# A change to a kernel

A Trainium2 kernel in Tile. Each change is traced through the code before it is run; then its result is given, and at the end why.

## The inputs

From the reference program:

~~~python
D_MODEL = 1024
BATCH = 1
SEQ = 256
DEPTH = 1
N_BRANCH = 4
BRANCH_WIDTH = 512
RWKV_HEADS = 8
RWKV_HEAD_DIM = BRANCH_WIDTH // RWKV_HEADS
RWKV_DECAY_RANK = 64
RWKV_ICL_RANK = 64
RWKV_VALUE_RANK = 32
RWKV_GATE_RANK = 128
RWKV_LNX_EPS = 64e-5
HGRN_HEADS = 4
HGRN_HEAD_DIM = BRANCH_WIDTH // HGRN_HEADS
MLSTM_HEADS = 4
MLSTM_HEAD_DIM = BRANCH_WIDTH // MLSTM_HEADS
CHUNK = 64
LRU_BLOCKS = 8
LRU_BLOCK_DIM = BRANCH_WIDTH // LRU_BLOCKS
LRU_C = 8.0
CONV_WIDTH = 4
N_EXPERTS = 32
TOP_K = 4
D_EXPERT = 1024
SWIGLU_LIMIT = 7.0
SWIGLU_ALPHA = 1.702
EXPERT_BLOCK = 128
D_PLE = 256
LN_EPS = 1e-5
NORM_EPS = 1e-6
DEEPNORM_ALPHA = (2 * DEPTH) ** 0.25
DEEPNORM_BETA = (8 * DEPTH) ** -0.25
RWKV_SPLITS = (BRANCH_WIDTH, BRANCH_WIDTH, BRANCH_WIDTH, RWKV_DECAY_RANK, RWKV_ICL_RANK, RWKV_GATE_RANK)
RWKV_COLS = 3 * BRANCH_WIDTH + RWKV_DECAY_RANK + RWKV_ICL_RANK + RWKV_GATE_RANK
HGRN_COLS = 4 * BRANCH_WIDTH
MLSTM_COLS = 4 * BRANCH_WIDTH + 2 * MLSTM_HEADS
~~~

The reference program's inputs, by name, type and shape:

~~~text
x: float32 [1, 256, 1024]
p: float32 [1, 1, 256, 256]
w_in_first: float32 [1024, 11016]
w_in_rest: float32 [0, 1024, 11048]
rwkv_mu: float32 [1, 1792]
rwkv_w0: float32 [1, 512]
rwkv_w2: float32 [1, 64, 512]
rwkv_a0: float32 [1, 512]
rwkv_a2: float32 [1, 64, 512]
rwkv_v0: float32 [0, 512]
rwkv_v2: float32 [0, 32, 512]
rwkv_g2: float32 [1, 128, 512]
rwkv_k_k: float32 [1, 512]
rwkv_k_a: float32 [1, 512]
rwkv_r_k: float32 [1, 8, 64]
rwkv_lnx_g: float32 [1, 512]
rwkv_lnx_b: float32 [1, 512]
hgrn_lower_bounds: float32 [1, 512]
hgrn_norm_w: float32 [1, 512]
mlstm_conv_w: float32 [1, 4, 1024]
mlstm_conv_b: float32 [1, 1024]
mlstm_i_bias: float32 [1, 4]
mlstm_f_bias: float32 [1, 4]
mlstm_norm_w: float32 [1, 512]
lru_conv_w: float32 [1, 4, 512]
lru_conv_b: float32 [1, 512]
lru_wx: float32 [1, 8, 64, 64]
lru_bx: float32 [1, 8, 64]
lru_wa: float32 [1, 8, 64, 64]
lru_ba: float32 [1, 8, 64]
lru_lambda: float32 [1, 512]
w_branch: float32 [1, 4, 512, 1024]
w_out: float32 [1, 1024, 1024]
ln1_g: float32 [1, 1024]
ln1_b: float32 [1, 1024]
router_w: float32 [1, 1024, 32]
router_b: float32 [1, 32]
expert_w_gu: float32 [1, 32, 1024, 2048]
expert_b_gu: float32 [1, 32, 2048]
expert_w_down: float32 [1, 32, 1024, 1024]
expert_b_down: float32 [1, 32, 1024]
ple_gate_w: float32 [1, 1024, 1024]
ple_proj_w: float32 [1, 256, 1024]
ln2_g: float32 [1, 1024]
ln2_b: float32 [1, 1024]
~~~

## The kernel

This version passes the check below. Parts that the changes do not touch are left out, as marked.

~~~python
import math
from contextlib import ExitStack
import numpy as np
import concourse.bass as bass
import concourse.tile as tile
from concourse import mybir
from concourse._compat import with_exitstack
F32 = mybir.dt.float32
F32R = mybir.dt.float32r
I32 = mybir.dt.int32
U32 = mybir.dt.uint32
AF = mybir.ActivationFunctionType
ALU = mybir.AluOpType
AX = mybir.AxisListType
PSUM = bass.MemoryType.PSUM
D = 1024
T = 256
# ... lines 18 to 34 left out
    out += cols("hf", H0 + 512) + cols("hq", H0) + rows("hi", H0 + 1024) + rows("hg", H0 + 1536)
    out += [("mif0", [(M0 + 2048, 4), (None, 28), (M0 + 2052, 4)], (0, KT))]
    out += cols("mq", M0) + cols("mk", M0 + 512) + rows("mv", M0 + 1024) + rows("mo", M0 + 1536)
    out += cols("lx", L0) + cols("lg", L0 + 512)
    for n in range(4):
        out += cols("g%d" % n, G0 + n * D, D)
    return out
BLOCKS = _blocks()
BLK = {}
_o = 0
for _n, _c, _k in BLOCKS:
    BLK[_n] = (_o, sum(c for _, c in _c), _k[1] - _k[0])
    _o += BLK[_n][1] * BLK[_n][2]
WTOT = _o
PCN = [("mu", 14), ("w0", 4), ("a0", 4), ("kk", 4), ("ka", 4), ("rk", 4), ("hlb", 4), ("mcw", 32), ("mcb", 8),
       ("lcw", 16), ("lcb", 4), ("lbx", 4), ("lba", 4), ("lam", 4), ("ib", 1), ("fb", 1), ("l1g", 8), ("l1b", 8), ("rb", 1), ("hnw", 4), ("mnw", 4),
       ("lnxg", 4), ("lnxb", 4)]
PC = {}
_o = 0
for _n, _c in PCN:
    PC[_n] = _o
    _o += _c
NPC = _o
RW = {}
_o = 0
for _n, _c in [("ln2g", 1024), ("ln2b", 1024)]:
    RW[_n] = (_o, _c)
    _o += _c
# ... lines 63 to 74 stand in the diff
    p = np.arange(128)
    def put(name, v):
# ... lines 77 to 86 stand in the diff
    half = (p // 32) % 2
    put("eye32", np.arange(32)[None, :, None] == half[:, None, None] + 2 * np.arange(16)[None, None, :])
    sel = np.zeros((128, 4, 128))
    for h in range(4):
        sel[h, h] = -1.0
    put("sel", sel)
    put("sel3", p[:, None] % 32 == np.arange(32)[None, :])
    put("tri", p[:, None] <= p[None, :])
    lv = np.zeros((128, len(LEVELS), 64), np.int32)
    s, t = p[:, None] % 64, np.arange(64)[None, :]
    for i, b in enumerate(LEVELS):
        lv[:, i] = (s // b % 2 == 0) & (t // b == s // b + 1) if b else s == t
    return c, lv.reshape(128, -1)
AGE = 13
class Arena:
    G, B = 32, 2048 // 32
    def __init__(self, t, cols):
        self.t, self.n = t, cols // self.G
        self.used = np.zeros(self.n, bool)
        self.freed = np.zeros(self.n, np.int64)
        self.now, self.live, self.peak, self.tight, self.low = 1, {}, 0, False, False
    def get(self, shape, dt=F32):
        n = int(np.prod(shape[1:]))
        g = -(-n // self.G)
        if g > self.n:
            return None
        w = np.lib.stride_tricks.sliding_window_view(np.where(self.used, 1 << 60, self.freed), g).max(axis=1)
        if not self.tight:
            edge = np.flatnonzero(np.diff(np.concatenate([[True], self.used, [True]]).astype(int)))
            for a, b in edge.reshape(-1, 2):
                w[a:max(a, b - g + 1)] = [(b - a - g if v < self.now - AGE else v + (1 << 30)) for v in w[a:max(a, b - g + 1)]]
        if self.tight:
            B = self.B
            if g >= B:
                w = np.where(np.arange(len(w)) % B, 1 << 60, w)
            else:
                whole = np.repeat(~self.used[:self.n // B * B].reshape(-1, B).any(axis=1), B)
                whole = np.append(whole, np.zeros(self.n - len(whole), bool))
                w = w + np.where(np.lib.stride_tricks.sliding_window_view(whole, g).any(axis=1), 1 << 40, 0)
        if self.low:
            w = np.where(w < 1 << 60, w >> 40 << 40, w) + np.arange(len(w))
        o = int(np.argmin(w))
        if w[o] >= 1 << 60:
            return None
        self.used[o:o + g] = True
# ... lines 132 to 140 left out
    def blocks(self):
        return int((~self.used[:self.n // self.B * self.B].reshape(-1, self.B).any(axis=1)).sum())
# ... lines 143 to 167 left out
def hybrid_kernel(ctx: ExitStack, tc: tile.TileContext, xT, x, w_in, pc_d, rows_d, cn_d, lv_d, wa2, g2, lrub, w_br,
                  w_out, rw_d, w_gu, b_gu, w_dn, b_dn, pT, w_pg, w_pp, out, dbg=None):
    nc = tc.nc
    V, G, S, PE, SY = nc.vector, nc.gpsimd, nc.scalar, nc.tensor, nc.sync
# ... lines 172 to 174 left out
    more = []
    late, clock = [], [0]
    def al(shape, dt=F32):
        while True:
            for a in [ar] + [a for a, _ in more]:
                ap = a.get(shape, dt)
                if ap is not None:
                    return ap
            if not late:
                break
            release(late.pop(0)[1])
        t = sl.get(F32)
        more.append((Arena(t, 2048), t))
        return more[-1][0].get(shape, dt)
# ... lines 189 to 197 left out
    def fr(*aps):
        for ap in aps:
            release(ap)
    def fr_later(*aps):
        late.extend((clock[0] + LAG, ap) for ap in aps)
# ... lines 203 to 211 left out
    def bank():
        assert banks, "no bank"
        i = banks.pop(0)
        t = psp.tile([128, 512], F32, name="bank%d" % i, tag="bank%d" % i)
        bank_of[id(t)] = i, t
        return t
    def done_with(*ts):
        for t in ts:
            banks.append(bank_of.pop(id(t))[0])
    def flat(a):
        n = len(a.shape) - 1
        return a if n == 1 else a.rearrange({2: "p a b -> p (a b)", 3: "p a b c -> p (a b c)",
                                             4: "p a b c d -> p (a b c d)"}[n])
    def fetch(src, shape, dt=F32):
        t = al(shape, dt)
        SY.dma_start(flat(t) if len(src.shape) == 2 else t, src)
        return t
    def in_slot(t, shape):
        n = int(np.prod(shape[1:]))
# ... lines 231 to 241 left out
    def pump():
        while st["next"] < len(stream):
# ... lines 244 to 284 left out
            else:
                SY.dma_start(flat(ready[key]) if len(src.shape) == 2 else ready[key], src)
# ... lines 287 to 293 left out
    def split(src, lo_eng=None):
        n = int(np.prod(src.shape[1:]))
# ... lines 296 to 299 left out
        S.copy(hi, src)
# ... lines 301 to 303 left out
        PE.matmul(o, a[0], b[0], start=first, stop=False)
        PE.matmul(o, a[0], b[1], start=False, stop=False)
        PE.matmul(o, a[1], b[0], start=False, stop=last)
# ... lines 307 to 312 left out
    def z_unit(key, off, m, last, use, name, half=None, mate=None):
        v = {}
        def pre():
            wt = ready[key]
            if key == "xw0":
# ... lines 318 to 320 left out
                for k in range(0, KT, n):
                    kk = slice(k, k + n)
                    if not last:
                        S.copy(xh[:, kk], xin[:, kk])
                        V.tensor_sub(xl[:, kk], xin[:, kk], xh[:, kk])
                    S.copy(hi[:, kk], wt[:, kk, off:off + m])
# ... lines 327 to 356 left out
    def z_tok(name, use):
        v = {}
        for i in range(2):
            key = name + str(i)
            want_block(key)
            for k0 in (0, 2):
# ... lines 363 to 366 left out
                def mm(i=i, k0=k0, key=key):
# ... lines 368 to 370 left out
                    for k in range(2):
                        kk = 4 * i + k0 + k
                        for t in range(2):
                            tt = slice(t * 128, t * 128 + 128)
# ... lines 375 to 383 left out
    def C(name):
        o, n = CN[name]
        return lz["cn"][:, o:o + n] if o < KEPT else lz["cn2"][:, o - KEPT:o - KEPT + n]
# ... lines 387 to 390 left out
    def col3(a, w):
        return a.rearrange("p (c o) -> p c o", o=1).to_broadcast([128, a.shape[1], w])
# ... lines 393 to 407 left out
    def to_channels(n, ytok, gain, more=None):
        y = new_y(n)
        for c2 in range(2):
            p = [bank(), bank()]
            for c in range(2):
                for t in range(2):
                    o = (2 * c2 + c) * 128
                    PE.transpose(p[c][:, t * 128:t * 128 + 128], ytok[t][:, o:o + 128], C("ident"))
            if more is not None:
                yield from more(c2, p, y)
                continue
            for c in range(2):
                i = 2 * c2 + c
                S.activation(y[1][:, i], p[c][:, :T], AF.Copy, scale=P(gain, i))
# ... lines 422 to 427 left out
        if dbg is not None and name in dbg:
            for t in range(2):
                SY.dma_start(dbg[name][t * 128:t * 128 + 128], ys[t])
    def rsqrt(a):
        G.tensor_tensor(a, a, lz["half"].to_broadcast(list(a.shape)), op=ALU.pow)
    def head_norm(y, eps, width, mean):
# ... lines 434 to 436 left out
        if mean:
            V.tensor_reduce(sm[:, 0], yv, axis=AX.X, op=ALU.add)
            V.tensor_scalar_mul(sm[:, 0], sm[:, 0], 1.0 / width)
            V.tensor_sub(yv, yv, hb(sm[:, 0], width))
        y2 = al([128, 512])
        S.activation(y2, y, AF.Square)
        yield
        va = sm[:, 1]
        V.tensor_reduce(va, hv(y2, width), axis=AX.X, op=ALU.add)
        V.tensor_scalar(va, va, 1.0 / width, eps, op0=ALU.mult, op1=ALU.add)
        rsqrt(va)
        yield
        V.tensor_mul(yv, yv, hb(va, width))
        fr(sm, y2)
        yield
    Z = {}
    def dest(name):
        if name not in Z:
            Z[name] = b4()
        return Z[name]
    def shifted(z, i, o):
        m = P("mu", i)
        S.activation(o, z, AF.Copy, scale=Z["omu"][:, i:i + 1])
        V.scalar_tensor_tensor(o[:, 1:], z[:, :T - 1], m, o[:, 1:], op0=ALU.mult, op1=ALU.add)
    def use_xw(c, z):
        if c == 0:
            Z["omu"] = al([128, 14])
            V.tensor_scalar(Z["omu"], pcs("mu", 14), -1.0, 1.0, op0=ALU.mult, op1=ALU.add)
        Z["xw" + str(c)] = al([128, T])
        shifted(z, 12 + c, Z["xw" + str(c)])
    z_units("xw", 2, use_xw)
# ... lines 468 to 473 stand in the diff
        G.memset(smask[:, :, 0:1], 0.0)
        yield from until("xw1")
        xwa, xg = Z["xw0"], Z["xw1"]
        S.activation(xwa[:64], xwa[:64], AF.Tanh)
        S.activation(xg, xg, AF.Sigmoid)
        yield
        sw, av = b4(), b4()
        for c2 in range(2):
            p = [bank(), bank()]
            for c in (0, 1):
                cc = slice((2 * c2 + c) * 128, (2 * c2 + c) * 128 + 128)
                for q in range(2):
                    PE.matmul(p[q][:, c * T:c * T + T], lz["wa2"][64 * q:64 * q + 64, cc], xwa[64 * q:64 * q + 64],
                              start=True, stop=True)
            for q, (o, b0) in enumerate(((sw, "w0"), (av, "a0"))):
                for c in (0, 1):
                    S.activation(o[:, 2 * c2 + c], p[q][:, c * T:c * T + T], AF.Sigmoid, bias=P(b0, 2 * c2 + c))
            done_with(*p)
            yield
        fr(xwa, lz["wa2"])
        Lp, Lx = b4(), b4()
        for c in range(4):
            V.tensor_tensor_scan(Lp[:, c], flat(smask), sw[:, c], 0.0, op0=ALU.mult, op1=ALU.add)
        yield
        G.tensor_sub(Lx, Lp, sw)
        fr(sw, smask)
        ka1 = al([128, 4])
        G.tensor_scalar(ka1, pcs("ka", 4), -1.0, 1.0, op0=ALU.mult, op1=ALU.add)
        eL, eLx, emL = b4(), b4(), b4()
        S.activation(eL, Lp, AF.Exp, scale=-KAPPA)
        yield
        S.activation(emL, Lp, AF.Exp, scale=KAPPA)
        S.activation(eLx, Lx, AF.Exp, scale=-KAPPA)
        fr(Lp, Lx)
        yield from until("k3")
        zk = Z["k"]
        kk, sq, rn = b4(), b4(), b4()
        V.tensor_mul(kk, zk, PB("kk"))
        kp = b4()
        for c in range(4):
            S.activation(kp[:, c], av[:, c], AF.Identity, scale=P("ka", c), bias=ka1[:, c:c + 1])
        fr(ka1)
        yield
        G.tensor_mul(kp, kp, zk)
        S.activation(sq, kk, AF.Square)
        yield
# ... lines 520 to 526 stand in the diff
        yield
        BK_t = sl.get(F32)
        BK = in_slot(BK_t, [128, 4, 512]).rearrange("p c (n i s) -> p c n i s", n=4, i=2)
        AR_t = sl.get(F32)
        AR = in_slot(AR_t, [128, 4, 512]).rearrange("p c (n i s) -> p c n i s", n=4, i=2)
        def ch(t):
            return t.rearrange("p c (n s) -> p (c n) s", s=64)
        def pick(t, i):
            return t.rearrange("p c n i s -> p (c n) i s")[:, :, i, :]
        V.tensor_scalar_max(rn, rn, 1e-12)
        G.tensor_mul(pick(BK, 1), ch(kp), ch(emL))
        for c in range(8):
            q = slice(c % 2 * 128, c % 2 * 128 + 128)
            V.reciprocal(rn[:, c // 2, q], rn[:, c // 2, q])
            yield
        V.tensor_mul(kk, kk, rn)
        fr(rn)
        yield
        yield from until("r3")
        zr = Z["r"]
        V.tensor_mul(av, av, kk)
        G.tensor_mul(pick(AR, 1), ch(zr), ch(eL))
        V.tensor_mul(pick(BK, 0), ch(av), ch(emL))
        yield
        V.tensor_mul(pick(AR, 0), ch(kk), ch(eLx))
        eLc = al([128, 4, 4])
        G.tensor_copy(eLc, eL.rearrange("p c (n s) -> p c n s", s=64)[:, :, :, 63])
        fr(av, kk, zk, emL, eLx, eL)
        yield
        MA, MR = [[al([128, 2, 4, 64]) for c in range(4)] for i in range(2)]
        rmask = C("rmask").rearrange("p (o s) -> p o s", o=1).to_broadcast([128, 4, 128])
        hn = [m.rearrange("p h n s -> p (h n) s") for m in MA]
        nbd = dram.tile([2, 32, 32, 32], F32, name="nbd")
        G.tensor_mul(zr, zr, PB("rk"))
        G.tensor_mul(zr, zr, kp)
# ... lines 562 to 565 left out
                             hn[c][32 * d:32 * d + 32, :, 32 * d:32 * d + 32])
        for c in range(4):
            p = [bank(), bank()]
            for n in range(4):
                for j in range(2):
                    q = slice(64 * j, 64 * j + 64)
                    PE.matmul(p[j][:, n * 128:n * 128 + 128], flat(BK[q, c, n]), flat(AR[q, c, n]), start=True,
                              stop=True)
            for j in range(2):
                pj = p[j].rearrange("p (n s) -> p n s", n=4)
                for i, m in enumerate((MA, MR)):
                    s = slice(64 * i, 64 * i + 64)
                    V.tensor_mul(m[c][:, j], pj[:, :, s], rmask[:, :, s])
            done_with(*p)
            if c:
                nb_out(c - 1)
            yield
        nb_out(3)
        NB = al([128, 32, 32])
        for d in range(2):
            for half in range(2):
                q = (d * 2 + half) * 32
                SY.dma_start(NB[q:q + 32], nbd[d])
        X, prd = al([128, 32, 16]), al([128, 31, 16])
        G.tensor_copy(X, C("eye32").rearrange("p (a b) -> p a b", a=32))
        yield
        yield from until("v3")
        vp = Z["v"]
# ... lines 594 to 600 stand in the diff
        BKt_t = sl.get(F32)
        BKt = in_slot(BKt_t, [128, 4, 512])
        VS = []
        def token_major():
            for n in range(4):
                p = bank()
                for c in range(4):
                    PE.transpose(p[:, c * 128:c * 128 + 128], flat(BK[:, c, n]), C("ident"))
                S.copy(BKt[:, n], p)
                done_with(p)
                yield
                p = bank()
                for c in range(4):
                    if n:
                        PE.transpose(p[:, c * 128:c * 128 + 128], vp[:, c, 64 * n - 64:64 * n + 64], C("ident"))
                    else:
                        PE.matmul(p[64:128, c * 128:c * 128 + 128], vp[:, c, 0:64], C("ident"), start=True, stop=True)
                VS.append(al([128, 512]))
                S.copy(VS[n][64:128], p[64:128])
                done_with(p)
                yield
        tm = token_major()
        for i in range(31):
            m, a = 31 - i, i // 2 + 1
            G.tensor_mul(prd[:, :m, :a], NB[:, i, i + 1:].rearrange("p (t o) -> p t o", o=1).to_broadcast([128, m, a]),
                         X[:, i:i + 1, :a].to_broadcast([128, m, a]))
            G.tensor_sub(X[:, i + 1:, :a], X[:, i + 1:, :a], prd[:, :m, :a])
            if i % 3 == 2:
                next(tm, None)
                yield
        XT = al([128, 16, 32])
        G.tensor_copy(XT, X.rearrange("p i k -> p k i"))
        fr_later(NB, X, prd)
        for _ in tm:
            yield
        sl.free(BK_t)
        fr(vp)
        YT = al([64, 32, 64])
        XQ = al([64, 32, 32])
        X11, Q = XQ[0:32], XQ[32:64]
        G.memset(YT[32:64, :, 0:32], 0.0)
        xtd = dram.tile([2, 32, 16, 2, 32], F32, name="xtd")
        for d in range(2):
            for half in range(2):
                q = (d * 2 + half) * 32
                SY.dma_start(xtd[d, :, :, half], XT[q:q + 32])
# ... lines 647 to 658 stand in the diff
            yield
        V.transpose(X11, YT[0:32, :, 0:32])
        yield
        yield
        for i in range(2):
            p = bank()
            for b in range(16):
                PE.matmul(p[32:64, b * 32:b * 32 + 32], hn[2 * i + b // 8][0:32, b % 8, 32:64], X11[:, i * 16 + b],
                          start=True, stop=True)
            V.tensor_copy(Q[:, i * 16:i * 16 + 16], p[32:64].rearrange("p (b s) -> p b s", b=16))
            done_with(p)
        fr(*MA)
        yield
        for i in range(2):
            p = bank()
            for b in range(16):
                PE.matmul(p[0:32, b * 32:b * 32 + 32], Q[:, i * 16 + b], YT[32:64, i * 16 + b, 32:64],
                          start=True, stop=True)
            V.tensor_scalar_mul(YT[0:32, i * 16:i * 16 + 16, 32:64], p[0:32].rearrange("p (b s) -> p b s", b=16), -1.0)
            done_with(p)
# ... lines 679 to 685 stand in the diff
            fr(r0)
            yield from head_norm(y, 64e-5, 64, True)
            yA.append(y)
        def ungated(c2, p, y):
            cc = slice(2 * c2, 2 * c2 + 2)
            yc, pg = al([128, 2, T]), bank()
            for c in range(2):
                i = 2 * c2 + c
                S.activation(yc[:, c], p[c][:, :T], AF.Identity, scale=P("lnxg", i), bias=P("lnxb", i))
                PE.matmul(pg[:, c * T:c * T + T], lz["g2"][:, i * 128:i * 128 + 128], Z["xw1"], start=True, stop=True)
            done_with(*p)
            G.tensor_add(yc, yc, zr[:, cc])
            yield
            V.tensor_mul(yc, yc, pg.rearrange("p (c t) -> p c t", c=2))
            done_with(pg)
            S.copy(y[1][:, cc], yc)
            yield
            V.tensor_sub(y[2][:, cc], yc, y[1][:, cc])
            fr(yc)
        fin = None
        for n in range(4):
            rhs = VS[n][0:64]
            if n % 2 == 0:
                r0 = al([128, 512])
# ... lines 710 to 716 stand in the diff
            else:
                G.memset(r0[0:64], 0.0)
# ... lines 719 to 747 stand in the diff
            for h in range(8):
                PE.matmul(py[64 * (n % 2):64 * (n % 2) + 64, h * 64:h * 64 + 64], MR[h // 2][:, h % 2, n],
                          VS[n][:, h * 64:h * 64 + 64], start=True, stop=True)
            if n % 2:
                y = al([128, 512])
                S.copy(y, py)
                done_with(py)
                if n == 1:
                    fin = finish(0, y, r0)
                else:
                    for _ in fin:
                        yield
                    fin = finish(1, y, r0)
            if n == 2:
                next(fin, None)
            yield
            if fin is not None:
                next(fin, None)
        for _ in fin:
            yield
        sl.free(AR_t)
        sl.free(BKt_t)
        fr(state, YT, eLc, *MR, *VS)
        dump("yA", yA)
        yield from to_channels(0, yA, None, ungated)
        fr(zr, Z["xw1"], lz["g2"])
    z_units("hf", 4, lambda c, z: S.copy(dest("hf")[:, c], z))
    z_units("hq", 4, lambda c, z: S.copy(dest("hq")[:, c], z))
# ... lines 776 to 781 left out
    z_tok("hi", use_tok("hi", AF.Copy))
    z_tok("hg", use_tok("hg", AF.Copy))
    def hgrn():
# ... lines 785 to 797 left out
        S.activation(ta, ta, AF.Exp, scale=-1.0)
        S.activation(tb, zf, AF.Exp, scale=-1.0)
        yield
        G.tensor_scalar_min(tb, tb, 1e18)
        S.activation(ta, ta, AF.Ln, bias=1.0)
        V.scalar_tensor_tensor(hP, zf, 0.0, ta, op0=ALU.min, op1=ALU.subtract)
        yield
        for c in range(4):
            S.activation(tb[:, c], tb[:, c], AF.Ln, scale=lb[:, c:c + 1], bias=1.0)
        yield
        S.activation(hk, zf, AF.Sigmoid, scale=-1.0)
# ... lines 809 to 821 left out
        def prods(b, k, q):
            p = bank()
            for t in range(2):
                for h in range(4):
                    o = slice((t * 4 + h) * 64, (t * 4 + h) * 64 + 64)
                    for g in range(2):
                        gg = slice(t * 128 + g * 64, t * 128 + g * 64 + 64)
                        PE.matmul(p[64 * g:64 * g + 64, o], k[:, h, gg], q[:, h, gg], start=True, stop=True)
            i = LEVELS.index(b)
            V.copy_predicated(near, lz["lv"][:, i:i + 1, :].to_broadcast([128, 8, 64]), hv(p, 64))
# ... lines 832 to 835 left out
        while b <= 128:
# ... lines 837 to 841 left out
            if b < 128:
                n = 512 // b
                G.tensor_add(two(hS, 0), two(hS, 0), two(hP, 1)[:, :, b - 1:b].to_broadcast([128, n, b]))
                V.tensor_add(two(hP, 1), two(hP, 1), two(hP, 0)[:, :, b - 1:b].to_broadcast([128, n, b]))
# ... lines 846 to 861 left out
        for t in range(2):
            G.memset(att[t][64:128, :, 0:64], 0.0)
            S.copy(att[t][0:64, :, 64:128], p[64 * t:64 * t + 64, 0:256].rearrange("p (h c) -> p h c", h=4))
            for g in range(2):
                gg = slice(64 * g, 64 * g + 64)
# ... lines 867 to 871 left out
        S.copy(att[2], hv(p))
# ... lines 873 to 882 left out
        for t in range(2):
            p = bank()
            for h in range(4):
                o = p[:, h * 128:h * 128 + 128]
                cc = slice(h * 128, h * 128 + 128)
# ... lines 888 to 901 left out
    def conv(z, acc, w, nt, c, bias):
        S.activation(acc, z, AF.Identity, scale=P(w, 3 * nt + c), bias=P(bias, c))
# ... lines 904 to 914 left out
    def use_mv(t, z):
# ... lines 916 to 918 left out
        S.copy(Z["mv"][:, t, :, 0:128], hv(z))
    z_tok("mv", use_mv)
    z_tok("mo", use_tok("mo", AF.Sigmoid))
    def mlstm():
# ... lines 923 to 927 left out
        S.activation(lf4[32:36], lf4[32:36], AF.Exp, scale=-1.0)
        S.activation(lf4[32:36], lf4[32:36], AF.Ln, bias=1.0)
        V.scalar_tensor_tensor(lf4[32:36], i4[32:36], 0.0, lf4[32:36], op0=ALU.min, op1=ALU.subtract)
        S.copy(lf4[0:4], lf4[32:36])
        yield
        one4 = C("ones")[0:4, 0:1].to_broadcast([4, 256])
# ... lines 934 to 937 left out
        S.copy(R4[32:36], F4[0:4])
# ... lines 939 to 942 left out
        for t in range(2):
            PE.transpose(p[:, t * 36:t * 36 + 36], R4[:, t * 128:t * 128 + 128], C("ident")[0:36, 0:36])
        S.copy(gm, p[:, :72].rearrange("p (t r) -> p t r", t=2))
        done_with(p)
        S.activation(emt, gm[:, :, 32:36], AF.Exp, scale=-1.0)
        W0, W1 = b4(), al([128, 4, 128])
        for h2 in range(2):
            p = bank()
            for j in range(2):
                PE.matmul(p[:, j * T:j * T + T], C("sel")[0:4, (2 * h2 + j) * 128:(2 * h2 + j) * 128 + 128], G4[0:4],
# ... lines 953 to 962 left out
        tri = C("tri").rearrange("p (o t) -> p o t", o=1).to_broadcast([128, 4, 128])
# ... lines 964 to 978 left out
        for h2 in range(2):
# ... lines 980 to 983 left out
            hh = slice(2 * h2, 2 * h2 + 2)
# ... lines 985 to 991 left out
        V.scalar_tensor_tensor(W1, hv(p), SC, W1, op0=ALU.mult, op1=ALU.mult)
# ... lines 993 to 997 left out
        for t in range(2):
            p = [bank(), bank()]
            pv = [a[:, 0:258].rearrange("p (h v) -> p h v", h=2) for a in p]
            for h in range(4):
                o = pv[h // 2][:, h % 2]
# ... lines 1003 to 1008 left out
            for a in range(2):
                S.activation(den[:, 2 * a:2 * a + 2], pv[a][:, :, 128:129], AF.Abs)
            V.tensor_max(flat(den), flat(den), emt[:, t])
            V.reciprocal(den, den)
            for a in range(2):
                V.tensor_mul(hv(y)[:, 2 * a:2 * a + 2], pv[a][:, :, 0:128], den[:, 2 * a:2 * a + 2].to_broadcast([128, 2, 128]))
# ... lines 1015 to 1018 left out
            G.tensor_mul(y, y, mo[:, t])
            yC.append(y)
        fr(W0, W1, mv, mo, emt)
        yield
        dump("yC", yC)
        yield from to_channels(2, yC, "mnw")
    z_units("lx", 4, lambda c, z: conv(z, dest("lx")[:, c], "lcw", 4, c, "lcb"))
    z_units("lg", 4, lambda c, z: S.activation(dest("lg")[:, c], z, AF.Gelu_apprx_tanh))
    def lru():
        yield from until("hf0")
        lam = pcs("lam", 4)
        lt = [al([128, 4]) for i in range(4)]
        S.activation(lt[0], lam, AF.Abs)
        S.activation(lt[0], lt[0], AF.Exp, scale=-1.0)
        G.tensor_scalar_add(lt[1], lt[0], 2.0)
        V.reciprocal(lt[1], lt[1])
        G.tensor_mul(lt[0], lt[0], lt[1])
        G.tensor_mul(lt[1], lt[0], lt[0])
        G.memset(lt[2], 1.0 / 17)
        for k in range(15, 0, -2):
            G.tensor_mul(lt[2], lt[2], lt[1])
            G.tensor_scalar_add(lt[2], lt[2], 1.0 / k)
        G.tensor_mul(lt[2], lt[2], lt[0])
        G.tensor_scalar_mul(lt[2], lt[2], 2.0)
        G.tensor_scalar_min(lt[3], lam, 0.0)
        G.tensor_sub(lt[3], lt[3], lt[2])
        nla, nln = al([128, 4]), al([128, 4])
        G.tensor_scalar_mul(nla, lt[3], 8.0)
# ... lines 1047 to 1060 stand in the diff
            if c % 2:
                yield
        G.tensor_mul(gx, gx, xc)
        fr(lrub_s, xc)
        la, u1 = b4(), b4()
        for c in range(4):
            S.activation(u1[:, c], ga[:, c], AF.Tanh, scale=nln[:, c:c + 1])
        yield
        for c in range(4):
            S.activation(la[:, c], ga[:, c], AF.Exp, scale=nla[:, c:c + 1])
        yield
        V.tensor_scalar_add(ga, u1, 1.0)
        for c in range(8):
            q = slice(c % 2 * 128, c % 2 * 128 + 128)
            V.reciprocal(ga[:, c // 2, q], ga[:, c // 2, q])
            yield
        G.tensor_mul(u1, u1, ga)
        yield
        S.activation(u1, u1, AF.Sqrt, scale=2.0)
        yield
        G.memset(u1[:, :, 0:1], 1.0)
        V.tensor_mul(gx, gx, u1)
        fr(ga, u1)
        lh = b4()
        yield
        for c in range(4):
            V.tensor_tensor_scan(lh[:, c], la[:, c], gx[:, c], 0.0, op0=ALU.mult, op1=ALU.add)
        fr(la, gx, nla, nln)
# ... lines 1089 to 1093 left out
        S.copy(y[1], lh)
# ... lines 1095 to 1113 left out
    def branch_units(n, ds=range(4)):
        first, final = n == ORD[0], n == ORD[3]
        for d2 in ds:
            key = "b%d%d" % (n, d2 // 2)
            if d2 % 2 == 0:
                want(key, w_br[n, :, 2048 * (d2 // 2):2048 * (d2 // 2) + 2048], [128, 2, 1024])
# ... lines 1120 to 1124 left out
            def mm(d2=d2, v=v):
# ... lines 1126 to 1128 left out
                for j in range(2):
                    for c in range(4):
                        o = slice((j * 4 + c) * 128, (j * 4 + c) * 128 + 128)
                        mm3(p[:, j * T:j * T + T], (hi[:, o], lo[:, o]), (yh[:, c], yl[:, c]), c == 0, c == 3)
                sl.free(t)
            def post(d2=d2, v=v):
                pv = v["p"].rearrange("p (j t) -> p j t", j=2)
                dd = slice(2 * d2, 2 * d2 + 2)
# ... lines 1137 to 1139 left out
                if first:
                    V.tensor_mul(m, sg, pv)
                else:
                    V.tensor_mul(sg, sg, pv)
# ... lines 1144 to 1146 left out
                if final:
# ... lines 1148 to 1151 left out
                    S.copy(mh, m)
# ... lines 1153 to 1160 left out
    def out_units():
# ... lines 1162 to 1166 left out
        def mm(ds, parts, last):
            for t, o, n in parts:
                tt = slice(t * 128, t * 128 + 128)
# ... lines 1170 to 1180 left out
        for q in range(4):
            want("wo%d" % q, w_out[256 * q:256 * q + 256].rearrange("(k p) c -> p k c", p=128), [128, 2, 1024])
# ... lines 1183 to 1218 left out
    lz["pc"] = fetch(pc_d, [128, NPC])
    lz["half"] = al([128, 1])
    G.memset(lz["half"], -0.5)
    lz["wa2"] = fetch(wa2, [128, W])
    st["ahead"] = 3
    pump()
    lz["cn"] = fetch(cn_d[:, 0:KEPT], [128, KEPT])
    lz["cn2"] = fetch(cn_d[:, KEPT:NCN], [128, NCN - KEPT])
    lz["lv"] = fetch(lv_d, [128, len(LEVELS), 64], I32)
    lz["g2"] = fetch(g2, [128, W])
# ... lines 1229 to 1234 left out
    for u in range(-2, L + 1):
# ... lines 1236 to 1244 left out
        if u >= 1:
# ... lines 1246 to 1248 left out
            if units[u - 1][4] == LATE:
                ar.tight = ar.low = True
                st["ahead"], st["slots"] = 1 << 30, 4
                lz["x1"] = [fetch(x[t * 128:t * 128 + 128], [128, D]) for t in range(2)]
                lz["rsup"] = ohp.tile([128, 256], F32R, name="rsup", bufs=1)
                S.copy(lz["rsup"][:, 0:128], C("sup"))
                S.copy(lz["rsup"][:, 128:256], C("ones"))
                lz["rw"] = fetch(rw_d, [128, KT, NE])
                ar.low = False
            if units[u - 1][4] == "g0_7":
# ... lines 1259 to 1263 left out
                for j, src in enumerate((b_gu[:, 0:D], b_gu[:, D:2 * D], b_dn)):
                    SY.dma_start(lz["bias"][j * NE:j * NE + NE], src)
                lz["pT"] = fetch(pT, [128, 2, T])
# ... lines 1267 to 1292 left out
    def turned(t):
        for k2 in range(4):
            for j in range(2):
                o = (2 * k2 + j) * 128
                PE.transpose(tp[k2][:, j * T + t * 128:j * T + t * 128 + 128], x1[t][:, o:o + 128], C("ident"))
# ... lines 1298 to 1309 left out
    def gained(o, p, k2):
        for j in range(2):
            k = 2 * k2 + j
            if j:
                S.activation(o[:, k], p[:, j * T:j * T + T], AF.Identity, scale=P("l1g", k), bias=P("l1b", k))
# ... lines 1315 to 1317 left out
    def residual(t):
        for j in range(2):
            p = bank()
            for k in range(4):
                PE.transpose(p[:, k * 128:k * 128 + 128], xT1[:, 4 * j + k, t * 128:t * 128 + 128], C("ident"))
            S.activation(moe[t][:, j * 512:j * 512 + 512], p, AF.Copy, scale=ALPHA)
# ... lines 1324 to 1336 left out
    for t in range(2):
        PE.matmul(pl[:, t * NE:t * NE + NE], lgT[:, t * 128:t * 128 + 128], C("sel3"), start=True, stop=True)
# ... lines 1339 to 1341 left out
    def select(i):
        ses[i] = al([3 * NE, 2 * CAP])
        G.tensor_copy(ses[i].rearrange("p (e s) -> p e s", e=2), col3(C("sel3")[:, 2 * i:2 * i + 2], CAP)[0:3 * NE])
    bias, early = lz["bias"], []
    def biased(p, se, c0, b0):
# ... lines 1347 to 1349 left out
        bs = slice(b0, b0 + NE)
        PE.matmul(p, se[bs], bias[bs, c0 % D:c0 % D + 512], start=True, stop=False)
    iota = C("iota")
    def over(a, n):
        return a.rearrange("p t (o j) -> p t o j", o=1).to_broadcast([128, 2, n, a.shape[2]])
# ... lines 1355 to 1367 left out
    V.tensor_tensor(oh4, iota[:, 0:NE].rearrange("p (t e o) -> p t e o", t=1, o=1).to_broadcast([128, 2, NE, 4]),
                    over(f8[:, :, 0:4], NE), op=ALU.is_equal)
    with nc.allow_low_precision(reason="every sum is 0 or 1"):
        V.tensor_reduce(mk, oh4, axis=AX.X, op=ALU.add)
# ... lines 1372 to 1377 left out
    V.tensor_sub(e4, m8[:, :, 0:4], m8[:, :, 0:1].to_broadcast([128, 2, 4]))
# ... lines 1379 to 1382 left out
    def weigh():
        V.tensor_reduce(sm, e4, axis=AX.X, op=ALU.add)
        V.reciprocal(sm, sm)
        V.tensor_mul(e4, e4, sm.to_broadcast([128, 2, 4]))
        V.tensor_mul(oh4, oh4, over(e4, NE))
        V.tensor_reduce(gw, oh4, axis=AX.X, op=ALU.add)
        fr(m8, i8, f8, e4, sm, oh4)
    def gather(q):
        oh = ohp.tile([128, 2, 4, CAP], F32R, name="oh")
        io = iota[:, 1:1 + CAP].rearrange("p (o s) -> p o s", o=1).to_broadcast([128, 4, CAP])
# ... lines 1393 to 1398 left out
        for k2 in range(KT // 2):
            p = bank()
            for j in range(2):
                k = 2 * k2 + j
                for t in range(2):
                    for i in range(2):
                        PE.matmul(p[:, j * 256:j * 256 + 256], x1s[t][1 + i][:, k * 128:k * 128 + 128], flat(oh[:, t]),
# ... lines 1406 to 1418 left out
        for e2 in range(2):
            for t in range(2):
                PE.transpose(p[:, (e2 * 2 + t) * 128:(e2 * 2 + t) * 128 + 128], flat(pg[:, t, 2 * e2:2 * e2 + 2]),
                             C("ident"))
        S.copy(pgT, p.rearrange("p (a b c) -> p a b c", a=2, b=2))
# ... lines 1424 to 1429 left out
    def swiglu(g_, u_, s_, pg):
        V.tensor_scalar_min(g_, pg[0], 7.0)
        S.activation(s_, g_, AF.Sigmoid, scale=1.702)
        V.tensor_scalar(u_, pg[1], -7.0, 7.0, op0=ALU.max, op1=ALU.min)
        V.tensor_mul(g_, g_, s_)
        V.scalar_tensor_tensor(u_, u_, 1.0, g_, op0=ALU.add, op1=ALU.mult)
# ... lines 1436 to 1460 left out
    def ending(ex, lhs, se, pgT):
        ps, ys, bs = [bank(), bank()], [], slice(2 * NE, 3 * NE)
        part = [slice(h * 256, h * 256 + 256) for h in range(2)]
# ... lines 1464 to 1473 left out
        for h in range(2):
# ... lines 1475 to 1480 left out
            S.copy(ys[h], ps[h][:, 0:256])
# ... lines 1482 to 1486 left out
    def pair(i, filler):
# ... lines 1488 to 1494 left out
        def turn(j):
            p = bank()
            for f in range(4):
                PE.transpose(p[:, f * 128:f * 128 + 128], us[j][:, f * 128:f * 128 + 128], C("ident"))
            S.copy(hT[:, 4 * j:4 * j + 4], p.rearrange("p (f s) -> p f s", f=4))
# ... lines 1500 to 1533 left out
        for j in range(2):
# ... lines 1535 to 1542 left out
            S.copy(y, p)
# ... lines 1544 to 1546 left out
    def ple(j):
        cc = slice(j * 512, j * 512 + 512)
# ... lines 1549 to 1575 left out
    def overflow(e, ec, blk_no):
        s0 = 1 + CAP + blk_no * OB
        em = al([128, NE])
        V.tensor_scalar(em, iota[:, 0:NE], ec, None, op0=ALU.is_equal)
# ... lines 1580 to 1582 left out
        V.tensor_mul(tmp[0:3 * NE], C("sel3")[0:3 * NE], em[0:3 * NE])
        V.tensor_reduce(col[0:3 * NE, 0:1], tmp[0:3 * NE], axis=AX.X, op=ALU.add)
        V.tensor_copy(se[:, 0:OB], col[0:3 * NE, 0:1].to_broadcast([3 * NE, OB]))
        oh = ov["oh"]
        pg = al([128, 2, 4 * CAP])
        for t in range(2):
            V.tensor_mul(tmp, rk[:, t], em)
            V.tensor_reduce(col[:, 0:1], tmp, axis=AX.X, op=ALU.add)
            V.tensor_mul(tmp, gw[:, t], em)
            V.tensor_reduce(col[:, 1:2], tmp, axis=AX.X, op=ALU.add)
            V.tensor_scalar(oh[:, t, 0:OB], iota[:, s0:s0 + OB], col[:, 0:1], None, op0=ALU.is_equal)
            V.tensor_scalar_mul(pg[:, t, 0:OB], oh[:, t, 0:OB], col[:, 1:2])
        xg = al([128, KT, 4 * CAP])
        for k in range(KT):
# ... lines 1597 to 1601 left out
            S.activation(xg[:, k, 0:OB], p[:, 0:OB], AF.Identity, scale=P("l1g", k), bias=P("l1b", k))
        pgT = al([128, 2, 2, 128])
        p = some()
        for t in range(2):
            PE.transpose(p[0:OB, t * 128:t * 128 + 128], pg[:, t, 0:OB], C("ident"))
        S.copy(pgT[0:OB, 0], p[0:OB, 0:256].rearrange("p (b c) -> p b c", b=2))
# ... lines 1608 to 1614 left out
        for j in range(2):
            pq = []
            for half in range(2):
                p = some()
                bs = slice(half * NE, half * NE + NE)
                PE.matmul(p[0:OB], se[bs, 0:OB], bias[bs, j * 512:j * 512 + 512], start=True, stop=False)
                w = dyn(w_gu, slice(half * D + j * 512, half * D + j * 512 + 512))
# ... lines 1622 to 1629 left out
            for f in range(4):
                PE.transpose(p[:, f * 128:f * 128 + OB], up_[0:OB, f * 128:f * 128 + 128], C("ident")[0:OB, 0:OB])
            S.copy(hT[:, 4 * j:4 * j + 4, 0:OB], p.rearrange("p (f s) -> p f s", f=4)[:, :, 0:OB])
            fr(ga_, up_, sg_)
        y = al([128, D])
        for j in range(2):
            cc = slice(j * 512, j * 512 + 512)
# ... lines 1637 to 1642 left out
            S.copy(y[0:OB, cc], p[0:OB])
# ... lines 1644 to 1651 left out
        ob.extend(bank() for i in range(6))
# ... lines 1653 to 1668 left out
    for i in range(NE // 2):
        if i == 1:
# ... lines 1671 to 1674 left out
            V.tensor_reduce(cmx, p[0:1, 0:NE], axis=AX.X, op=ALU.max)
# ... lines 1676 to 1687 left out
        def filler(i=i):
            if i == 0:
                st["keep"] = 5
            if i == NE // 2 - 2:
                for name in ("ln2g", "ln2b"):
                    wide[name] = al([128, D])
                    for j in range(2):
                        cc = slice(j * 512, j * 512 + 512)
                        p = bank()
                        PE.matmul(p, narrow["one"], narrow[name][:, cc], start=True, stop=True)
                        S.copy(wide[name][:, cc], p)
# ... lines 1699 to 1717 left out
    for t, j in ((0, 1), (0, 0), (1, 0), (1, 1)):
        m, cc = m2[t], slice(j * 512, j * 512 + 512)
        o = moe[t][:, cc]
        if (t, j) == (0, 1):
            S.activation(o, o, AF.Identity, scale=m[:, 2:3], bias=m[:, 3:4])
            G.tensor_mul(o, o, wide["ln2g"][:, cc])
            G.tensor_add(o, o, wide["ln2b"][:, cc])
        else:
            V.scalar_tensor_tensor(o, o, m[:, 0:1], wide["ln2g"][:, cc], op0=ALU.subtract, op1=ALU.mult)
            V.scalar_tensor_tensor(o, o, m[:, 2:3], wide["ln2b"][:, cc], op0=ALU.mult, op1=ALU.add)
        (S if (t, j) == (0, 1) else SY).dma_start(out[t * 128:t * 128 + 128, cc], o)
def _layout(i):
    f = np.ascontiguousarray
    w = i["w_in_first"].reshape(KT, 128, -1)
    parts = []
    for _, segs, (k0, k1) in BLOCKS:
        cols = [w[k0:k1, :, o:o + n] if o is not None else np.zeros((k1 - k0, 128, n), w.dtype) for o, n in segs]
        blk = np.concatenate(cols, axis=2)
        parts.append(blk.transpose(1, 0, 2).reshape(128, -1))
    w_in = np.concatenate(parts, axis=1)
    def ch(a):
        return a.reshape(-1, 128).T
    def col4(a, q=0):
        o = np.zeros((128, 1), a.dtype)
        o[q:q + 4, 0] = a.reshape(-1)
        return o
    def col(a):
        return np.concatenate([a.reshape(-1, 1), np.zeros((128 - a.size, 1), a.dtype)])
    pc = np.concatenate(
        [ch(i["rwkv_mu"]), ch(i["rwkv_w0"]), ch(i["rwkv_a0"]), ch(i["rwkv_k_k"]), ch(i["rwkv_k_a"]), ch(i["rwkv_r_k"]),
         ch(i["hgrn_lower_bounds"]), ch(i["mlstm_conv_w"]), ch(i["mlstm_conv_b"]), ch(i["lru_conv_w"]),
         ch(i["lru_conv_b"]), ch(i["lru_bx"]), ch(i["lru_ba"]), ch(i["lru_lambda"]), col4(i["mlstm_i_bias"]),
# ... lines 1750 to 1767 stand in the diff
        w_pp=f(i["ple_proj_w"][0]))
_INS = ["xT", "x", "w_in", "pc_d", "rows_d", "cn_d", "lv_d", "wa2", "g2", "lrub", "w_br", "w_out", "rw_d", "w_gu",
        "b_gu", "w_dn", "b_dn", "pT", "w_pg", "w_pp"]
def kernel(**inputs):
    import concourse.bacc as bacc
    from concourse.bass_utils import run_bass_kernel_spmd
    laid = _layout({k: np.asarray(v) for k, v in inputs.items()})
    nc = bacc.Bacc("TRN2", target_bir_lowering=False, num_devices=1)
    arrays, args = {}, []
    for name in _INS:
        a = np.ascontiguousarray(laid[name])
        arrays["in_" + name] = a
        args.append(nc.dram_tensor("in_" + name, a.shape, mybir.dt.from_np(a.dtype), kind="ExternalInput").ap())
    out = nc.dram_tensor("out_0", (T, D), F32, kind="ExternalOutput").ap()
    with tile.TileContext(nc) as tc:
        hybrid_kernel(tc, *args, out)
    r = run_bass_kernel_spmd(nc, [arrays], core_ids=[0])
    return np.asarray(r.results[0]["out_0"]).reshape(1, T, D)
~~~

## The check

Each version is built for the chip and then run in the instruction-level simulator with its race detector on. The run must end, and the outputs must be finite and agree with the reference within bounds. A version can fail by a data race, a semaphore race, a deadlock, NaN or inf, wrong values, a read of memory that it has not written, or a refusal by the build. The simulator fills memory that was never written with NaN and refuses most reads of bytes that still belong to an earlier tile. Tile gives a tile its slot at its first write; tiles of one tag take their slots in the order in which the code first writes them, while other ready work may be reordered; a deadlock over slots is found when the kernel is built.

## Change 1, to the kernel above

~~~diff
--- before.py
+++ after.py
@@ -63,12 +63,12 @@
 NRW = _o
 CN = {}
 _o = 0
-for _n, _c in [("ident", 128), ("iota", 257), ("sel3", 32), ("bones", 128), ("sup", 128), ("ones", 128), ("hones", 2),
+for _n, _c in [("ident", 128), ("iota", 257), ("sel3", 32), ("sup", 128), ("ones", 128),
                ("rmask", 128), ("eye32", 512), ("sel", 4 * 128), ("tri", 128)]:
     CN[_n] = (_o, _c)
     _o += _c
 NCN = _o
-KEPT = CN["bones"][0]
+KEPT = CN["sup"][0]
 LEVELS = (0, 1, 2, 4, 8, 16, 32)
 def _constants():
     c = np.zeros((128, NCN), np.float32)
@@ -77,10 +77,8 @@
         o, n = CN[name]
         c[:, o:o + n] = np.asarray(v, np.float32).reshape(128, n)
     put("ident", np.eye(128))
-    put("bones", p[:, None] // 64 == p[None, :] // 64)
     put("sup", p[:, None] < p[None, :])
     put("ones", np.ones((128, 128)))
-    put("hones", p[:, None] // 64 == np.arange(2)[None, :])
     s, t = p % 64, p % 64
     put("rmask", np.where(p[None, :] < 64, s[:, None] < t[None, :], s[:, None] <= t[None, :]))
     put("iota", np.broadcast_to(np.arange(257), (128, 257)))
@@ -468,6 +466,10 @@
     z_units("k", 4, lambda c, z: shifted(z, 4 + c, dest("k")[:, c]))
     z_units("r", 4, lambda c, z: shifted(z, c, dest("r")[:, c]))
     z_units("v", 4, lambda c, z: shifted(z, 8 + c, dest("v")[:, c]))
+    def head_sums(o, a):
+        for j in range(2):
+            q = slice(64 * j, 64 * j + 64)
+            PE.matmul(o[q], C("ones")[q, 0:64], a[q], start=True, stop=True)
     def rwkv():
         smask = al([128, 4, 64])
         G.memset(smask, 1.0)
@@ -520,7 +522,7 @@
         for c2 in range(2):
             p = bank()
             for c in (0, 1):
-                PE.matmul(p[:, c * T:c * T + T], C("bones"), sq[:, 2 * c2 + c], start=True, stop=True)
+                head_sums(p[:, c * T:c * T + T], sq[:, 2 * c2 + c])
             S.activation(rn[:, 2 * c2:2 * c2 + 2], p.rearrange("p (c t) -> p c t", c=2), AF.Sqrt)
             done_with(p)
         fr(sq)
@@ -594,7 +596,7 @@
         for c2 in range(2):
             p, cc = bank(), slice(2 * c2, 2 * c2 + 2)
             for c in range(2):
-                PE.matmul(p[:, c * T:c * T + T], C("bones"), zr[:, 2 * c2 + c], start=True, stop=True)
+                head_sums(p[:, c * T:c * T + T], zr[:, 2 * c2 + c])
             V.tensor_mul(zr[:, cc], vp[:, cc], p.rearrange("p (c t) -> p c t", c=2))
             done_with(p)
         yield
@@ -647,12 +649,17 @@
         fr_later(XT)
         for d in range(2):
             SY.dma_start(YT[32 * d:32 * d + 32, :, 32 * d:32 * d + 32], xtd[d].rearrange("b k h i -> (k h) b i"))
+        def heads(a, j):
+            return a.rearrange("p (c j v) -> p c j v", c=4, j=2)[:, :, j]
+        def pairs(p, j):
+            return p[64 * j:64 * j + 64, 0:256].rearrange("p (c v) -> p c v", c=4)
         def akv_of(n):
             p = bank()
             for h in range(8):
-                PE.matmul(p[0:64, h * 64:h * 64 + 64], MA[h // 2][64:128, h % 2, n], VS[n][64:128, h * 64:h * 64 + 64],
+                PE.matmul(pairs(p, h % 2)[:, h // 2], MA[h // 2][64:128, h % 2, n], VS[n][64:128, h * 64:h * 64 + 64],
                           start=True, stop=True)
-            S.copy(VS[n][0:64], p[0:64])
+            for j in range(2):
+                S.copy(heads(VS[n][0:64], j), pairs(p, j))
             done_with(p)
         for n in range(4):
             akv_of(n)
@@ -679,7 +686,6 @@
         fr(XQ)
         yield
         yA = []
-        bd = C("bones").rearrange("p (o v) -> p o v", o=1).to_broadcast([128, 4, 128])
         state = r0 = py = None
         def finish(t, y, r0):
             V.tensor_add(y, y, r0)
@@ -710,7 +716,9 @@
             if n:
                 p = bank()
                 for c in range(4):
-                    PE.matmul(p[:, c * 128:c * 128 + 128], flat(AR[:, c, n]), state[:, c], start=True, stop=True)
+                    for j in range(2):
+                        o, q = (2 * c + j) * 64, slice(64 * j, 64 * j + 64)
+                        PE.matmul(p[:, o:o + 64], flat(AR[q, c, n]), state[q, c], start=True, stop=True)
                 V.tensor_add(rhs, p[0:64], rhs)
                 S.copy(r0[64 * (n % 2):64 * (n % 2) + 64], p[64:128])
                 done_with(p)
@@ -719,29 +727,25 @@
             yield
             p = bank()
             for h in range(8):
-                PE.matmul(p[0:64, h * 64:h * 64 + 64], YT[:, h * 4 + n], rhs[:, h * 64:h * 64 + 64],
-                          start=True, stop=True)
-            V.tensor_scalar_mul(VS[n][0:64], p[0:64], -1.0)
+                PE.matmul(pairs(p, h % 2)[:, h // 2], YT[:, h * 4 + n], rhs[:, h * 64:h * 64 + 64], start=True, stop=True)
+            V.tensor_scalar_mul(heads(rhs, 0), pairs(p, 0), -1.0)
+            S.activation(heads(rhs, 1), pairs(p, 1), AF.Copy, scale=-1.0)
             done_with(p)
-            if n < 3:
-                elm = al([128, 4, 128])
-                G.tensor_mul(elm, eLc[:, :, n:n + 1].to_broadcast([128, 4, 128]), bd)
             yield
             if n < 3:
                 p = bank()
-                for c in range(4):
-                    PE.matmul(p[:, c * 128:c * 128 + 128], BKt[:, n, c * 128:c * 128 + 128],
-                              VS[n][:, c * 128:c * 128 + 128], start=True, stop=True)
-                sn = al([128, 4, 128])
-                pv = p.rearrange("p (c v) -> p c v", c=4)
+                for h in range(8):
+                    o = h * 64
+                    PE.matmul(pairs(p, h % 2)[:, h // 2], BKt[:, n, o:o + 64], VS[n][:, o:o + 64], start=True, stop=True)
+                sn = al([128, 4, 64])
+                pv, el = p[:, 0:256].rearrange("p (c v) -> p c v", c=4), eLc[:, :, n:n + 1].to_broadcast([128, 4, 64])
                 if n:
                     V.tensor_add(sn, pv, state)
-                    V.tensor_mul(sn, sn, elm)
-                    fr(state)
+                    V.tensor_mul(sn, sn, el)
+                    fr_later(state)
                 else:
-                    V.tensor_mul(sn, pv, elm)
+                    V.tensor_mul(sn, pv, el)
                 done_with(p)
-                fr(elm)
                 state = sn
             if n % 2 == 0:
                 py = bank()
@@ -1047,14 +1051,16 @@
         G.tensor_scalar_mul(nln, lt[3], -8.0)
         fr(*lt)
         yield from until("lx2")
-        lrub_s = fetch(lrub, [128, 8, 128])
+        lrub_s = fetch(lrub, [128, 8, 64])
         yield from until("lx3", "lg3", "g1_2")
         xc = Z["lx"]
         gx, ga = b4(), b4()
         for c in range(4):
             p = bank()
-            PE.matmul(p[:, :T], lrub_s[:, c], xc[:, c], start=True, stop=True)
-            PE.matmul(p[:, T:], lrub_s[:, 4 + c], xc[:, c], start=True, stop=True)
+            for i in range(2):
+                for j in range(2):
+                    q = slice(64 * j, 64 * j + 64)
+                    PE.matmul(p[q, i * T:i * T + T], lrub_s[q, 4 * i + c], xc[q, c], start=True, stop=True)
             S.activation(gx[:, c], p[:, :T], AF.Sigmoid, bias=P("lbx", c))
             S.activation(ga[:, c], p[:, T:], AF.Sigmoid, bias=P("lba", c))
             done_with(p)
@@ -1750,18 +1756,15 @@
          col4(i["mlstm_f_bias"], 32), ch(i["ln1_g"]), ch(i["ln1_b"]), col(i["router_b"]),
          ch(i["hgrn_norm_w"]), ch(i["mlstm_norm_w"]), ch(i["rwkv_lnx_g"]), ch(i["rwkv_lnx_b"])], axis=1)
     rows = np.concatenate([i["ln2_g"].reshape(-1), i["ln2_b"].reshape(-1)])[None]
-    bd = np.zeros((128, 2, 4, 128), i["lru_wx"].dtype)
-    for a, n in enumerate(("lru_wx", "lru_wa")):
-        for g in range(8):
-            o = 64 * (g % 2)
-            bd[o:o + 64, a, g // 2, o:o + 64] = i[n][0, g]
+    bd = np.stack([i[n][0].reshape(4, 2, 64, 64).transpose(1, 2, 0, 3).reshape(128, 4, 64) for n in ("lru_wx", "lru_wa")],
+                  axis=1)
     cn, lv = _constants()
     x = i["x"][0]
     wb = i["w_branch"][0].reshape(4, 4, 128, 8, 128).transpose(0, 2, 3, 1, 4).reshape(4, 128, 4096)
     return dict(
         xT=f(x.T.reshape(KT, 128, T).transpose(1, 0, 2)), x=f(x), w_in=f(w_in), pc_d=f(pc), rows_d=f(rows), cn_d=cn,
         lv_d=lv, wa2=f(np.concatenate([i["rwkv_w2"][0], i["rwkv_a2"][0]], axis=0)), g2=f(i["rwkv_g2"][0]),
-        lrub=f(bd.reshape(128, 8, 128)), w_br=f(wb), w_out=f(i["w_out"][0]),
+        lrub=f(bd.reshape(128, 8, 64)), w_br=f(wb), w_out=f(i["w_out"][0]),
         rw_d=f(i["router_w"][0].reshape(KT, 128, NE).transpose(1, 0, 2)), w_gu=f(i["expert_w_gu"][0]),
         b_gu=f(i["expert_b_gu"][0]), w_dn=f(i["expert_w_down"][0]), b_dn=f(i["expert_b_down"][0]),
         pT=f(i["p"][0, 0].T.reshape(2, 128, T).transpose(1, 0, 2)), w_pg=f(i["ple_gate_w"][0]),
~~~

### Trace

1. The diff, hunk by hunk.
- Constants: `bones` and `hones` leave `CN`; `KEPT` becomes `CN["sup"][0]`; their two `put` lines go.
- `head_sums(o, a)`: two 64×64 matmuls with `C("ones")[q, 0:64]`, used for `sq` and `zr`, one `bank()` per `c2`.
- `heads`, `pairs`; `akv_of` writes `pairs(p, h % 2)` and copies twice on ScalarE into `VS[n][0:64]`.
- `bd` removed.
- State read: eight matmuls `p[:, o:o + 64]` from `AR[q, c, n]` and `state[q, c]`, one bank.
- `YT` product into `pairs`; evacuation split between VectorE and ScalarE; `elm` removed; state update on `[128, 4, 64]`; `fr_later(state)`.
- LRU: `lrub_s` is `[128, 8, 64]`; four 64-row matmuls per bank.
- Host: `bd` packed without zero blocks; `lrub` is `(128, 8, 64)`.

2. Constants. The old `KEPT` was 128 + 257 + 32 = 417, the offset of `bones`. `sup` now starts at 417, so `KEPT` is unchanged and `cn2` shrinks by 130 columns: `sup` 0, `ones` 128, `rmask` 256. All printed readers go through `C(name)`, and none names `bones` or `hones`. `head_sums` reads `ones` in `cn2`, where `bones` lay, while `rmask` of the same tile is read between the two uses, so the tile is alive. The freeing of `cn2` is in lines left out.

3. `head_sums`. For j = 0: stationary `ones[0:64, 0:64]`, moving `a[0:64]` (64 × 256), output `o[0:64]`. For j = 1: partitions 64–127 for both operands and for the output. Each output partition receives the sum over its own head's 64 channels, which is what the block-diagonal `bones` gave. These are two row tiles in one bank; do they collide? The Trainium skill, "PSUM — Partial Sum Buffer", states the measured collision between row tiles per bank × quadrant, and quotes a stricter vendor rule per whole bank. Here j = 0 writes quadrants 0–1 and j = 1 quadrants 2–3, so no quadrant is shared. Under the stricter reading this would be a conflict too, and it comes earlier in the program. All 128 × 512 elements are written before the `Sqrt` reads them.

4. `akv_of`. `pairs(p, j)` is partitions 64j to 64j+63, columns 0:256, as `[64, 4, 64]`. h = 0 lands at partitions 0–63, columns 0:64; h = 1 at 64–127, columns 0:64; h = 4 at 0–63, columns 128:192; h = 7 at 64–127, columns 192:256. Operands always start at partition 64, so there is one row tile and two column tiles. `heads(a, j)` gives columns (2c + j)·64, matching head h = 2c + j. The copy for j = 1 moves partitions 64–127 to 0–63, the shift that `S.copy(r0[...], p[64:128])` makes with r0 at partition 0; one input, 64 partitions, quadrant-aligned starts. Both copies together fill all 512 columns of `VS[n][0:64]`.

5. State read, n = 1, 2, 3. The line is `PE.matmul(p[:, o:o + 64], flat(AR[q, c, n]), state[q, c], start=True, stop=True)`. `flat(AR[q, c, n])` is `[64, 128]`: K = 64, M = 128. The output `p[:, o:o + 64]` spans all 128 partitions.
- c = 0, j = 0: operand rows 0–63, columns 0:64, quadrants 0–3.
- c = 0, j = 1: operand rows 64–127, columns 64:128, quadrants 0–3.
- c = 2, j = 0: rows 0–63, columns 256:320.
- c = 3, j = 1: rows 64–127, columns 448:512.

The arithmetic is right: head 2c + j contracts over its own 64 channels, and the column layout equals the old one. But `p = bank()` is taken once, and consecutive matmuls alternate between row tile 0 and row tile 64 into the same bank and the same four quadrants. Does anything hold them apart? Both are TensorE instructions with disjoint columns and no data dependence, so only queue order stands between them. The Trainium skill, "TensorE: Matmul & The Clock Gate", states that matmuls in distinct row groups run concurrently, starting a few nanoseconds apart; in-order start and end does not keep them from overlapping. The PSUM page cited in step 3 states that two writes from different row tiles of one tiling mode into one bank × quadrant raise the collision, measured from 4 fp32 columns per matmul; these have 64. The existing row-tiled sites give each row tile its own bank: `p = [bank(), bank()]` with `p[q]` for `wa2`, and `p[j]` for the `BK`/`AR` product. No such line stands here. The conflict is met at n = 1, between the first two matmuls, on every schedule.

6. `YT` product. `YT[:, h * 4 + n]` is `[64, 64]` at partition 0, `rhs` at partitions 0–63: one row tile. VectorE then reads `pairs(p, 0)` (quadrants 0–1) and ScalarE `pairs(p, 1)` (quadrants 2–3) of one bank. The quadrants differ, and Tile's bank tracking serializes two engines on one bank of a tensor. Both writes to `rhs` follow the matmuls that read it, through the PSUM dependence. `activation` with `AF.Copy` and a constant scale is a legal ScalarE form from PSUM to SBUF. The neighbouring ScalarE copy into `r0` reads another bank.

7. State update. `BKt[:, n, o:o + 64]` is `[128, 64]`, K = 128 with full rows, so no row tiling. Head h lands on partitions 64(h % 2) + key and columns 64(h // 2) + value, which is the diagonal block that `elm` used to keep. `pv` covers `p[:, 0:256]`, wholly written by the eight matmuls. `el` broadcasts `eLc[:, :, n]` per channel, as before without the mask. n = 0 forms `state`; n = 1 and 2 add and scale; n = 3 only reads. `V.tensor_add(sn, pv, state)` has one PSUM input. With `elm` go only a GpSimd write and its VectorE reader. `fr_later` postpones the release of states 0 and 1, and the last state is freed by `fr(state, ...)`: three releases for three tiles.

8. LRU. `lru_wx[0]` of shape (8, 64, 64) is reshaped to (c, j, in, out) and transposed to (j, in, c, out): partition 64j + in, block g = 2c + j. Stacking on axis 1 gives index 4a + c, read as `lrub_s[q, 4 * i + c]`. Row tile j writes output partitions q only, the disjoint-quadrant case of step 3. Both 256-column halves are filled before the sigmoids.

9. Weighing. Values, shapes and first writes hold in steps 2, 4, 6, 7 and 8, and space shrinks. Steps 3 and 8 put two row tiles in one bank on separate quadrants, a possible conflict of the same class. Step 5 puts them in the same bank and quadrants with nothing but queue order, a conflict certain from n = 1. The forecast is a PSUM bank conflict reported as a data race at the state-read matmuls; a refusal at build of the same pattern ranks second.

Verdict before the run: it fails with a data race (chance of passing: 10 in 100).

### Result

The version failed with a data race.

~~~text
PsumBankConflict: PSUM bank conflict (core 0): PE WRITE(bank4_2212) and the earlier PE WRITE(bank4_2212) both use PSUM bank 4, partitions 0-31, and nothing orders them: the earlier instruction is PE instruction #1355 and engine PE is only synchronized with PE instructions through #1318. PSUM collision: two Tensor Engine matmuls from different row tiles (stationary operands at SBUF partitions 0 and 64, tiling mode 64x128) write the same PSUM bank quadrant (partitions 0-127 and 0-127) without ordering. The PE array runs different row tiles of one tiling mode concurrently; on trn2 this is NRT error 1004 (PSUM_COLLISION) at 4 or more fp32 columns per matmul and silently wrong sums at 1-2 columns.
Prior Instruction I-2213 :  PE Matmult wait:S[Activation_49]>=184 out=[dt.float32@bank4_2212_set:[[512, 128], [1, 64]]] in=[dt.float32@arena_58_set+5696:[[22720, 64], [1, 64]], dt.float32@slot10_513_set+128:[[2048, 64], [1, 128]]] start_tensor_calc=True stop_tensor_calc=True tile_size=(64, 128) tile_position=(0, 0) 
Current Instruction I-2214 :  PE Matmult out=[dt.float32@bank4_2212_set+64:[[512, 128], [1, 64]]] in=[dt.float32@arena_58_set+1459776:[[22720, 64], [1, 64]], dt.float32@slot10_513_set+131200:[[2048, 64], [1, 128]]] start_tensor_calc=True stop_tensor_calc=True tile_size=(64, 128) tile_position=(64, 0) 
~~~

## Trying a fix

Step 5 found this: I-2213 and I-2214 are its c = 0 pair at n = 1, both in bank 4, partitions 0-127, from rows 0 and 64. Each row tile needs its own bank; queue order cannot serve. The `head_sums` and LRU pairs keep separate quadrants.

~~~diff
--- before.py
+++ after.py
@@ -715,12 +715,13 @@
                 r0 = al([128, 512])
             if n:
-                p = bank()
+                p = [bank(), bank()]
                 for c in range(4):
                     for j in range(2):
-                        o, q = (2 * c + j) * 64, slice(64 * j, 64 * j + 64)
-                        PE.matmul(p[:, o:o + 64], flat(AR[q, c, n]), state[q, c], start=True, stop=True)
-                V.tensor_add(rhs, p[0:64], rhs)
-                S.copy(r0[64 * (n % 2):64 * (n % 2) + 64], p[64:128])
-                done_with(p)
+                        o, q = c * 64, slice(64 * j, 64 * j + 64)
+                        PE.matmul(p[j][:, o:o + 64], flat(AR[q, c, n]), state[q, c], start=True, stop=True)
+                for j in range(2):
+                    V.tensor_add(heads(rhs, j), pairs(p[j], 0), heads(rhs, j))
+                    S.copy(heads(r0[64 * (n % 2):64 * (n % 2) + 64], j), pairs(p[j], 1))
+                done_with(*p)
             else:
                 G.memset(r0[0:64], 0.0)
~~~

Row tile j now writes only `p[j]`, columns 0:256, and `heads` puts head 2c + j back at its columns of `rhs` and `r0`. The new risk is `assert banks`: at n = 1 and 3 the read needs two banks beside `py`, three in all, as many as `ungated` holds already. No yield falls inside the block. The other units' holdings are left out, but enough banks are likely; the LRU pairs use separate quadrants, so a pass is expected. Chance of passing: 85 in 100.

The patched version passed the check.

The run confirms the cause: with one bank per row tile the conflict is gone, and the guess that the left-out units leave enough banks held (the patched version was not run on a chip). It cures the fault and keeps the whole change, for a second bank and two more evacuation instructions per state read. The pass leaves the vendor's whole-bank wording for `head_sums` and the LRU matmuls unsettled.

## Why change 1 failed

The rule that decides is the one that the checker's message and the Trainium skill, "PSUM — Partial Sum Buffer", share: writes from different row tiles of one tiling mode may not meet unordered in one bank × quadrant, whatever their columns. It is a rule of the hardware, so a chip would be harmed too (not run on a chip). Before the change each state-read matmul used all 128 operand rows, a single row tile, so queue order was enough.

The trace in hindsight. Step 5 decided it and holds. The message prints no n, but the `AR` operand offsets +128 and +131200 (64 × 2048 + 128) match c = 0, n = 1, the first trip with `if n`. The doubt of steps 3 and 8 is settled for the checker: `head_sums` ran earlier without a report, and both sites stand in the patched version, which passed. The build did not refuse the pattern, which step 9 had ranked second. Step 2 left the freeing of `cn2` to left-out lines and inferred the tile's life from `rmask`; the patched version, which still reads `ones` there, passed. Step 7 is wrong in a detail that did not matter here: the GpSimd write of `elm` goes, but the VectorE multiply that read it stays and now reads `el`.

To carry over. When a change splits a matmul by operand rows into row tiles, such as 64-row matmuls at operand partitions 0 and 64, list the bank and output partitions of each: if two row tiles of one tiling mode share a bank and a quadrant, disjoint columns and queue order do not separate them. They need separate banks, separate quadrants, or a wait or an explicit drain that orders them; here each output spans all four quadrants, so separate quadrants were not open.
